# A change to a kernel

A Trainium2 kernel in raw Bass for eight cores. Each change is traced through the code before it is run; then its result is given, and at the end why.

## The inputs

From the reference program:

~~~python
D_MODEL = 1024
BATCH = 4
SEQ = 8192
DEPTH = 1
D_CONV = D_MODEL
CONV_WIDTH = 3
D_POOL = D_MODEL
POOL_WINDOWS = (2, 4, 8, 16)
N_POOL_GROUPS = len(POOL_WINDOWS)
POOL_GROUP = D_POOL // N_POOL_GROUPS
IN_COLS = 3 * D_CONV + D_POOL + 2 * D_MODEL
IN_SPLITS = (D_CONV, 2 * D_CONV, 3 * D_CONV, 3 * D_CONV + D_POOL, 3 * D_CONV + D_POOL + D_MODEL)
N_GROUPS = 8
EXPERTS_PER_GROUP = 8
N_EXPERTS = N_GROUPS * EXPERTS_PER_GROUP
TOP_K = 2
D_EXPERT = 512
MOE_BLOCK = 128
LN_EPS = 1e-5
DEEPNORM_ALPHA = (2.0 * DEPTH) ** 0.25
DEEPNORM_BETA = (8.0 * DEPTH) ** -0.25
N_MOD = 6
def setup_inputs(seed: int = 0) -> dict:
    key = jax.random.key(seed)
    ks = jax.random.split(key, 24)
    L = DEPTH
    beta = DEEPNORM_BETA
    def nrm(k, shape, s):
        return jax.random.normal(k, shape, jnp.float32) * s
    col_scale = jnp.concatenate([
        jnp.full((D_CONV,), beta, jnp.float32), jnp.ones((2 * D_CONV,), jnp.float32),
        jnp.full((D_POOL,), beta, jnp.float32), jnp.ones((2 * D_MODEL,), jnp.float32)])
    return {
        "x": nrm(ks[0], (BATCH, SEQ, D_MODEL), 1.0),
        "c": nrm(ks[1], (BATCH, D_MODEL), 1.0),
        "w_ada": nrm(ks[2], (L, D_MODEL, N_MOD * D_MODEL), 0.1 * D_MODEL ** -0.5),
        "b_ada": nrm(ks[3], (L, N_MOD * D_MODEL), 0.01),
        "w_in": nrm(ks[4], (L, D_MODEL, IN_COLS), D_MODEL ** -0.5) * col_scale,
        "conv_w": nrm(ks[5], (L, CONV_WIDTH, D_CONV), CONV_WIDTH ** -0.5),
        "w_out_conv": nrm(ks[6], (L, D_CONV, D_MODEL), beta * D_CONV ** -0.5),
        "w_pool": nrm(ks[7], (L, N_POOL_GROUPS, POOL_GROUP, POOL_GROUP), beta * POOL_GROUP ** -0.5),
        "pool_scale": 1.0 + nrm(ks[8], (L, D_POOL), 0.1),
        "w_o": nrm(ks[9], (L, D_MODEL, D_MODEL), beta * D_MODEL ** -0.5),
        "ln1_g": 1.0 + nrm(ks[10], (L, D_MODEL), 0.05),
        "ln1_b": nrm(ks[11], (L, D_MODEL), 0.02),
        "w_group": nrm(ks[12], (L, D_MODEL, N_GROUPS), D_MODEL ** -0.5),
        "b_group": nrm(ks[13], (L, N_GROUPS), 0.01),
        "w_router": nrm(ks[14], (L, D_MODEL, N_EXPERTS), D_MODEL ** -0.5),
        "b_router": nrm(ks[15], (L, N_GROUPS, EXPERTS_PER_GROUP), 0.01),
        "w_gate": nrm(ks[16], (L, N_EXPERTS, D_MODEL, D_EXPERT), D_MODEL ** -0.5),
        "w_up": nrm(ks[17], (L, N_EXPERTS, D_MODEL, D_EXPERT), beta * D_MODEL ** -0.5),
        "w_down": nrm(ks[18], (L, N_EXPERTS, D_EXPERT, D_MODEL), beta * D_EXPERT ** -0.5),
        "ln2_g": 1.0 + nrm(ks[19], (L, D_MODEL), 0.05),
        "ln2_b": nrm(ks[20], (L, D_MODEL), 0.02),
    }
~~~

## The kernel

This version passes the check below. Parts that the changes do not touch are left out, as marked.

~~~python
import contextlib
import dataclasses
import numpy as np
import concourse.bass as bass
import concourse.mybir as mybir
from concourse.bass_utils import run_bass_kernel_spmd
F32 = mybir.dt.float32
BF16 = mybir.dt.bfloat16
I32 = mybir.dt.int32
AF = mybir.ActivationFunctionType
ALU = mybir.AluOpType
AX = mybir.AxisListType
NCORES = 8
D = 1024
KD = 8
SEQ = 8192
TOK = 4096
HL = 16
T = 256
NT = TOK // T
NSUB = TOK // 128
NEXP = 64
DEXP = 512
CAP = 256
NBLK = NEXP * CAP // 128
# ... lines 26 to 29 left out
NPRE = 32
# ... lines 31 to 39 left out
def psum_order():
    ring = []
    def mixer(key):
        ring.append((key, mixer.n % 7))
        mixer.n += 1
    mixer.n = 0
    def conv(i, c0):
        mixer(("pv", i, c0))
        mixer(("pc", i, c0))
        mixer(("pb", i, c0))
    def wo(j):
        mixer(("wo", j, 0))
        mixer(("wo", j, 1))
    def route(j):
# ... lines 54 to 60 stand in the diff
            mixer(("hc", 0))
        conv(i, 0)
        if i == 1:
            for hh in range(2):
                mixer(("g1", hh))
            mixer(("rb",))
        if i > 0:
            wo(j0)
        conv(i, 2)
        if i > 0:
            wo(j1)
        if i == 0:
            mixer(("hc", 1))
        conv(i, 4)
        if i > 0:
            route(j0)
        conv(i, 6)
        if i == 0:
            mixer(("hp", 0))
            mixer(("hp", 1))
        mixer(("pp", i, 0))
        mixer(("pp", i, 2))
        if i > 0:
            route(j1)
        mixer(("pp", i, 4))
        mixer(("pp", i, 6))
# ... lines 87 to 98 stand in the diff
    for e in range(-1, NEXP):
        if e + 1 < NEXP:
            for b in range(2):
                for hh in range(2):
                    moe(("xb", (e + 1) * 2 + b, hh))
        if e >= 0:
            for f in range(4):
                moe(("gu", e, f))
            for b in range(2):
                for hh in range(2):
                    moe(("dn", e * 2 + b, hh))
        if e == 4:
            moe(("ad5",))
# ... lines 112 to 119 stand in the diff
        return nc.dram_tensor(name, list(shape), dt, kind="ExternalInput").ap()
    xs = din("xs", [TOK, D])
    xT = din("xT", [NT, 128, KD * T])
    xTh = din("xTh", [128, KD * HL])
    cvec = din("cvec", [128, KD])
    hm = din("hm", [128, 1])
    icnt = din("icnt", [128, 4 * T])
    w_ada = din("w_ada", [24, 128, KD * 256])
# ... lines 128 to 142 left out
    w_gate = din("w_gate", [NEXP, 128, KD * DEXP])
    w_up = din("w_up", [NEXP, 128, KD * DEXP])
    w_down = din("w_down", [NEXP, 128, 4 * D])
    out = nc.dram_tensor("out", [TOK, D], F32, kind="ExternalOutput").ap()
    n_dram = nc.dram_tensor("n_dram", [TOK, D], F32, kind="Internal").ap()
    rows_dram = nc.dram_tensor("rows_dram", [NEXP * CAP, D], F32, kind="Internal").ap()
    tokbuf = nc.dram_tensor("tokbuf", [NEXP * CAP, 1], F32, kind="Internal").ap()
    wgb = nc.dram_tensor("wgb", [NPRE, 128, KD * DEXP], BF16, kind="Internal").ap()
    wub = nc.dram_tensor("wub", [NPRE, 128, KD * DEXP], BF16, kind="Internal").ap()
    wdb = nc.dram_tensor("wdb", [NPRE, 128, 4 * D], BF16, kind="Internal").ap()
    AW = 53150
    with contextlib.ExitStack() as es:
        arena = es.enter_context(nc.sbuf_tensor("arena", [128, AW], F32))
        psb = [es.enter_context(nc.psum_tensor("ps%d" % b, [128, 512], F32))[:, :] for b in range(8)]
        def sem(name):
# ... lines 158 to 164 stand in the diff
            n = min(b, 7)
            count[n] += 1
            use[key] = Use(place[b], mm[n], ev[n], count[n])
        st = {"off": 0}
        def alloc(n, dt=F32):
            words = (n + 1) // 2 if dt == BF16 else n
            words = (words + 1) // 2 * 2
            a = arena[:, st["off"]:st["off"] + words]
            st["off"] += words
            assert st["off"] <= AW, st["off"]
            if dt != F32:
                a = a.bitcast(dt)
            return a[:, 0:n]
        def alloc_pair(n):
# ... lines 179 to 185 stand in the diff
        tokidi = alloc(NSUB, I32)
        tokidf = alloc(NSUB)
        epst = alloc(1)
        cvt = alloc(KD)
        cst = alloc(KD, BF16)
        modT = alloc(48)
        badT = alloc(48)
# ... lines 193 to 203 left out
        brt = alloc(72)
        uTh = alloc(KD * HL, BF16).rearrange("p (k n) -> p k n", k=KD)
        iota8 = alloc(8)
        mhalf = alloc(1)
        mone = alloc(1)
        iota8i = alloc(8, I32)
        S1f = alloc(NSUB)
# ... lines 211 to 217 stand in the diff
        wov = alloc(KD * D, BF16).rearrange("p (k n) -> p k n", k=KD)
        wa = [w.rearrange("p k n -> p (k n)").rearrange("p (q k n) -> p q k n", q=4, k=KD) for w in (wocv, wov)]
        wplv = alloc(4 * 2 * 256, BF16).rearrange("p (g k n) -> p g k n", g=4, k=2)
        wrtv = alloc(KD * 72).rearrange("p (k n) -> p k n", k=KD)
        bc_g1 = alloc(D)
        nTv = alloc(D).rearrange("p (k n) -> p k n", k=KD)
        wp = [t.bitcast(BF16).rearrange("p (k n) -> p k n", k=KD) for t in (nTv.rearrange("p k n -> p (k n)"), bc_g1)]
# ... lines 225 to 248 left out
        sg = [alloc(512), alloc(512)]
        wtmp = arena[:, st["off"] - 1024:st["off"] - 1024 + KD * 72].rearrange("p (k n) -> p k n", k=KD)
        m1b = [alloc(T), alloc(T)]
        m2b = alloc(T)
        lg = alloc(72)
        mx8 = alloc(8)
        gi8 = alloc(8, mybir.dt.uint32)
        gif = alloc(1)
        gsel = alloc(8)
        t9 = alloc(9)
        ex9 = alloc(9)
        sme = alloc(1)
        t64 = alloc(64)
        t64b = alloc(64)
        el = alloc(8)
        em8 = alloc(8)
        ei8 = alloc(8, mybir.dt.uint32)
        eif = alloc(2)
        oh1 = alloc(8)
        oh2 = alloc(8)
# ... lines 269 to 275 stand in the diff
        zer = t1p.rearrange("p c n -> p (c n)")[:, 0:128]
        print("SBUF words of the mixer:", st["off"], "of", AW)
        st["off"] = persist_end
        wexp = []
        for sl in range(3):
            a = alloc(KD * DEXP, BF16)
            b = alloc(KD * DEXP, BF16)
            c = alloc(4 * D, BF16)
            wexp.append((a.rearrange("p (k n) -> p k n", k=KD), b.rearrange("p (k n) -> p k n", k=KD),
                         c.rearrange("p (k n) -> p k n", k=4)))
        xg = [alloc(D) for _ in range(4)]
        xbT = [alloc(KD * CAP, BF16).rearrange("p (k n) -> p k n", k=KD) for _ in range(2)]
        sgt = [alloc(CAP), alloc(CAP)]
        actT = [alloc(4 * CAP, BF16).rearrange("p (k n) -> p k n", k=4) for _ in range(2)]
# ... lines 290 to 329 left out
        zer_ready = sem("zer_ready")
# ... lines 331 to 346 left out
        gm_done = sem("gm_done")
        st_done = sem("st_done")
        mv_done = sem("mv_done")
        rs_done = sem("rs_done")
        nb_done = sem("nb_done")
        n_ready = sem("n_ready")
        n_st = [sem("n_st%d" % s) for s in range(3)]
        rt = sem("rt")
        ex_done = sem("ex_done")
        a12_done = sem("a12_done")
        acc_done = sem("acc_done")
        sc_done = [sem("sc_done%d" % s) for s in range(4)]
        pre_done = sem("pre_done")
        mixer_end = sem("mixer_end")
        tkl_ld = sem("tkl_ld")
        tix_ready = sem("tix_ready")
        xg_zero = sem("xg_zero")
        wexp_ld = [[sem("wexp%s_ld%d" % (m, s)) for m in ("gu", "d")] for s in range(3)]
        wexp_cast = [[sem("wexp%s_cast%d" % (m, s)) for m in ("gu", "d")] for s in range(3)]
        xg_ld = [sem("xg_ld%d" % s) for s in range(4)]
# ... lines 367 to 383 left out
        fmv_done = sem("fmv_done")
        fsd_done = sem("fsd_done")
        frs_done = sem("frs_done")
        fnb_done = sem("fnb_done")
        fn_done = sem("fn_done")
        fg_done = sem("fg_done")
        fo_done = sem("fo_done")
        out_st = [sem("out_st%d" % s) for s in range(NBUF)]
        block = es.enter_context(nc.Block())
        RT = {k: n + 1 for n, k in enumerate((
            "mx8", "gi", "gif", "gsel", "t64", "el", "em8", "ei", "t9", "oh", "aoh_in", "aoh",
            "sme", "den", "w1", "w2", "tt", "sf", "si"))}
        def rtn(j, what):
            return j * len(RT) + RT[what]
        n_stored = [16 * ((NSUB - s + 2) // 3) for s in range(3)]
        @block.tensor
        def _(pe):
            def group(u):
                if u.n > 1:
                    pe.wait_ge(u.ev, u.n - 1)
                return u.ap
            def ada_piece(w, col):
                for cc in range(2):
                    for k in range(KD):
                        ins = pe.matmul(out=psb[7][:, col + cc:col + cc + 1], lhsT=w[:, k, cc * 128:(cc + 1) * 128],
# ... lines 409 to 419 left out
            def inproj_pair(key, i, cidx0):
                u = use[key]
# ... lines 422 to 472 left out
                    pe.wait_ge(h.ev, h.n)
                if j == 0:
                    pe.wait_ge(wrt_ready, 1)
                for k in range(KD):
                    ins = pe.matmul(out=ps, lhsT=nTv[:, k, :], rhs=wrtv[:, k, :], start=(k == 0), stop=(k == KD - 1))
                ins.then_inc(u.mm, 1)
            def route_c(j):
# ... lines 480 to 489 stand in the diff
                pe.wait_ge(win_ld[(32 + e) // 4], 16)
                pe.wait_ge(win_ld[(40 + e) // 4], 16)
                inproj_half(ps[:, 0:256], 32 + e, uTv[i % 2])
                inproj_half(ps[:, 256:512], 40 + e, uTv[i % 2]).then_inc(u.mm, 1)
                u = use["oc", i, e]
                ps = group(u)
                if e == 0:
# ... lines 497 to 515 left out
            for i in range(NT):
                j0, j1 = (i - 1) * 2, (i - 1) * 2 + 1
# ... lines 518 to 522 left out
                if i == 1:
                    for hh in range(2):
# ... lines 525 to 527 left out
                        for kk in range(4):
                            ins = pe.matmul(out=ps[:, kk * 128:(kk + 1) * 128], lhsT=ones, rhs=dgs[:, hh * 4 + kk, :],
# ... lines 530 to 534 left out
                    for k in range(KD):
                        ins = pe.matmul(out=ps[:, 0:72], lhsT=ones, rhs=wtmp[:, k, :], start=(k == 0), stop=(k == KD - 1))
                    ins.then_inc(u.mm, 1)
                if i > 0:
                    project(j0)
                conv(i, 2)
                if i > 0:
                    project(j1)
# ... lines 543 to 545 left out
                if i > 0:
                    route_a(j0)
                conv(i, 6)
                if i == 0:
                    halo_pool(0)
                    halo_pool(1)
                inproj_pair(("pp", i, 0), i, 24)
                if i > 0:
                    route_b(j0)
                inproj_pair(("pp", i, 2), i, 26)
# ... lines 556 to 563 stand in the diff
                for e in range(KD):
                    merge_gates(i, e)
# ... lines 566 to 573 stand in the diff
            for j in (NSUB - 2, NSUB - 1):
                project(j)
            for j in (NSUB - 2, NSUB - 1):
                route_a(j)
                route_b(j)
                route_c(j)
            pe.drain().then_inc(mixer_end, 1)
            def moe_prep(e):
# ... lines 582 to 592 left out
            def moe_ffn(e):
                wg_, wu_, wd_ = wexp[e % 3]
                if e < NPRE:
                    lg_, ld_ = wexp_ld[e % 3]
                    nld = 16 * (e // 3 + 1)
                else:
                    lg_, ld_ = wexp_cast[e % 3]
                    nld = 16 * ((e - NPRE) // 3 + 1)
# ... lines 601 to 650 left out
            for hh in range(2):
                u = use["g2", hh]
                ps = group(u)
                for kk in range(4):
                    kc = hh * 4 + kk
                    pe.wait_ge(dg2_ready, kc + 1)
                    ins = pe.matmul(out=ps[:, kk * 128:(kk + 1) * 128], lhsT=ones, rhs=dgs2[kc % 2], start=True, stop=True)
# ... lines 658 to 661 left out
        def _(a):
# ... lines 663 to 718 left out
            def route_a(j):
                if j > 0:
                    p = use["lg", j - 1]
                    a.wait_ge(p.mm, p.n)
                for hh in range(2):
                    u = use["hT", j, hh]
                    a.wait_ge(u.mm, u.n)
                    a.copy(out=nTv[:, hh * 4:(hh + 1) * 4, :],
                           in_=u.ap.rearrange("p (k n) -> p k n", k=4)).then_inc(u.ev, 1)
            def route_b(j):
                a.wait_ge(rt, rtn(j, "t9"))
                if j > 0:
                    a.wait_ge(rt, rtn(j - 1, "w2"))
                a.activation(out=ex9, in_=t9, func=AF.Exp).then_inc(ex_done, 1)
            def gates(i, e):
                n = i * KD + e
                u = use["gate", i, e]
                if n >= 2:
                    p = use["oc", (n - 2) // KD, (n - 2) % KD]
                    a.wait_ge(p.ev, p.n)
                if i == 1 and e == 0:
                    p = use["rb",]
                    a.wait_ge(p.mm, p.n)
                a.wait_ge(u.mm, u.n)
                a.activation(out=sg[e % 2], in_=u.ap, func=AF.Sigmoid).then_inc(u.ev, 1)
            def rows_bcast(name, dst):
                for hh in range(2):
                    u = use[name, hh]
                    a.wait_ge(u.mm, u.n)
                    a.copy(out=dst[:, hh * 512:(hh + 1) * 512], in_=u.ap).then_inc(u.ev, 1)
            a.wait_ge(small_ld, 8 * 16)
            a.activation(out=cst, in_=cvt, func=AF.Silu).then_inc(cs_ready, 1)
            for i in range(NT):
                j0, j1 = (i - 1) * 2, (i - 1) * 2 + 1
# ... lines 753 to 759 left out
                if i > 0:
                    normalise(j0)
# ... lines 762 to 764 left out
                if i > 0:
                    normalise(j1)
                    route_a(j0)
# ... lines 768 to 772 left out
                if i > 0:
                    route_b(j0)
                pool(i, 2)
                if i > 0:
                    route_a(j1)
                pool(i, 4)
                pool(i, 6)
                if i > 0:
                    route_b(j1)
# ... lines 782 to 829 left out
            def stage1(j):
                b = j % NBUF
                a.wait_ge(r1_ld[b], 16 * (j // NBUF + 1))
                a.activation(out=r1b[b], in_=r1b[b], func=AF.Identity, scale=W1[:, j:j + 1]).then_inc(r1w_done, 1)
# ... lines 834 to 846 left out
        def _(v):
            steps = {"pl": 0}
            def halo_conv(h):
# ... lines 850 to 852 left out
                v.scalar_tensor_tensor(out=zcar[:, h * 8:(h + 1) * 8], in0=u.ap[:, 8:16], scalar=hmt[:, 0:1], in1=hav,
                                       op0=ALU.mult, op1=ALU.mult).then_inc(u.ev, 1)
            def conv(i, c0):
# ... lines 856 to 865 left out
                v.tensor_tensor(out=ztp[:, :, 2:T + 2], in0=u.ap.rearrange("p (c n) -> p c n", c=2), in1=avp,
                                op=ALU.mult).then_inc(u.ev, 1)
                v.wait_ge(u.ev, u.n)
                v.wait_ge(t1_done, q + 1)
                for ii in range(2):
                    c = c0 + ii
                    v.scalar_tensor_tensor(out=t2p[:, ii, :], in0=ztp[:, ii, 1:T + 1],
                                           scalar=cw[:, c * 3 + 1:c * 3 + 2], in1=t1p[:, ii, :],
                                           op0=ALU.mult, op1=ALU.add).then_inc(t2_done, 1)
                for ii in range(2):
                    c = c0 + ii
                    v.wait_ge(t2_done, 2 * q + ii + 1)
                    ins = v.scalar_tensor_tensor(out=t1p[:, ii, :], in0=ztp[:, ii, 0:T], scalar=cw[:, c * 3:c * 3 + 1],
                                                 in1=t2p[:, ii, :], op0=ALU.mult, op1=ALU.add)
# ... lines 880 to 886 left out
                v.tensor_tensor(out=yaTv[:, c0:c0 + 2, :], in0=b.ap.rearrange("p (c n) -> p c n", c=2), in1=t1p,
                                op=ALU.mult).then_inc(b.ev, 1)
            def pool(i, c0):
                q = i * 4 + c0 // 2
                L = T + 15
                gi = c0 // 2
                w = WINS[gi]
# ... lines 894 to 900 left out
                while step < w:
# ... lines 902 to 904 left out
                    v.tensor_tensor(out=nb[:, :, nlo:L], in0=cur[:, :, nlo:L], in1=cur[:, :, nlo - step:L - step],
                                    op=ALU.add).then_inc(pl_step, 1)
# ... lines 907 to 912 left out
                if i == 0:
                    nb = ptm[ti]
                    v.wait_ge(ict_ld, 16)
                    v.tensor_tensor(out=nb[:, :, 15:L], in0=cur[:, :, 15:L],
                                    in1=ict[:, gi * T:(gi + 1) * T].unsqueeze(1).to_broadcast([128, 2, T]),
                                    op=ALU.mult).then_inc(pl_step, 1)
# ... lines 919 to 922 left out
                else:
                    v.scalar_tensor_tensor(out=poTv[:, c0:c0 + 2, :], in0=cur[:, :, 15:L], scalar=1.0 / w,
                                           in1=pbp[:, :, 15:L], op0=ALU.mult, op1=ALU.subtract).then_inc(po_done, 1)
            def residual(j):
                x = xres[j % 3]
                v.wait_ge(xres_ld[j % 3], 16 * (j // 3 + 1))
                for hh in range(2):
# ... lines 930 to 934 left out
                    v.tensor_tensor(out=u.ap, in0=u.ap, in1=bc_g1[:, hh * 512:(hh + 1) * 512],
                                    op=ALU.mult).then_inc(gm_done, 1)
                for hh in range(2):
# ... lines 938 to 940 left out
                    v.scalar_tensor_tensor(out=half, in0=half, scalar=ALPHA, in1=u.ap, op0=ALU.mult,
                                           op1=ALU.add).then_inc(u.ev, 1)
# ... lines 943 to 951 left out
            def route_b(j):
                def done(what):
                    v.wait_ge(rt, rtn(j, what))
                g3 = gsel.unsqueeze(2).to_broadcast([128, 8, 8])
                u = use["lg", j]
                v.wait_ge(u.mm, u.n)
                v.tensor_tensor(out=lg, in0=u.ap, in1=brt, op=ALU.add).then_inc(u.ev, 1)
                v.wait_ge(u.ev, u.n)
                v.max(out=mx8, in_=lg[:, 0:8]).then_inc(rt, 1)
                done("mx8")
                v.max_index(out=gi8, in_max=mx8, in_values=lg[:, 0:8]).then_inc(rt, 1)
                done("gi")
                v.tensor_copy(out=gif, in_=gi8[:, 0:1]).then_inc(rt, 1)
                done("gif")
                if j > 0:
                    v.wait_ge(ex_done, j)
                v.tensor_scalar(out=t9[:, 0:8], in0=lg[:, 0:8], scalar1=mx8[:, 0:1], scalar2=None, op0=ALU.subtract)
                v.tensor_scalar(out=gsel, in0=iota8, scalar1=gif[:, 0:1], scalar2=None, op0=ALU.is_equal).then_inc(rt, 1)
                done("gsel")
                v.tensor_tensor(out=t64.rearrange("p (g e) -> p g e", g=8),
                                in0=lg[:, 8:72].rearrange("p (g e) -> p g e", g=8), in1=g3, op=ALU.mult).then_inc(rt, 1)
                done("t64")
                v.tensor_reduce(out=el, in_=t64.rearrange("p (g e) -> p e g", g=8), axis=AX.X, op=ALU.add).then_inc(rt, 1)
                done("el")
                v.max(out=em8, in_=el).then_inc(rt, 1)
                done("em8")
                v.max_index(out=ei8, in_max=em8, in_values=el).then_inc(rt, 1)
                v.tensor_tensor(out=t9[:, 8:9], in0=em8[:, 1:2], in1=em8[:, 0:1], op=ALU.subtract).then_inc(rt, 1)
                done("ei")
                v.tensor_copy(out=eif, in_=ei8[:, 0:2]).then_inc(rt, 1)
                done("oh")
                if j > 0:
                    p = use["rk", j - 1]
                    v.wait_ge(p.mm, p.n)
                    v.wait_ge(acc_done, j)
                    v.wait_ge(rt, rtn(j - 1, "tt"))
                v.tensor_scalar(out=oh1, in0=iota8, scalar1=eif[:, 0:1], scalar2=None, op0=ALU.is_equal)
                v.tensor_scalar(out=oh2, in0=iota8, scalar1=eif[:, 1:2], scalar2=None, op0=ALU.is_equal).then_inc(rt, 1)
                done("aoh_in")
                v.tensor_tensor(out=A1.rearrange("p (g e) -> p g e", g=8), in0=g3,
                                in1=oh1.unsqueeze(1).to_broadcast([128, 8, 8]), op=ALU.mult)
                v.tensor_tensor(out=A2o.rearrange("p (g e) -> p g e", g=8), in0=g3,
                                in1=oh2.unsqueeze(1).to_broadcast([128, 8, 8]), op=ALU.mult).then_inc(a12_done, 1)
                v.wait_ge(a12_done, j + 1)
                v.tensor_tensor(out=Aoh, in0=A1, in1=A2o, op=ALU.add).then_inc(rt, 1)
            def route_c(j):
                v.wait_ge(ex_done, j + 1)
                v.reduce_sum(out=sme, in_=ex9[:, 0:8], axis=AX.X).then_inc(rt, 1)
                v.wait_ge(rt, rtn(j, "sme"))
                v.scalar_tensor_tensor(out=wA, in0=ex9[:, 8:9], scalar=1.0, in1=sme, op0=ALU.add,
                                       op1=ALU.mult).then_inc(rt, 1)
                v.wait_ge(rt, rtn(j, "den"))
                v.reciprocal(out=W1[:, j:j + 1], in_=wA).then_inc(rt, 1)
                v.wait_ge(rt, rtn(j, "w1"))
# ... lines 1006 to 1012 stand in the diff
                v.tensor_tensor(out=t64b, in0=A2o, in1=RC, op=ALU.mult).then_inc(rt, 1)
                v.wait_ge(rt, rtn(j, "tt"))
                v.reduce_sum(out=S1f[:, j:j + 1], in_=t64, axis=AX.X)
                v.reduce_sum(out=S2f[:, j:j + 1], in_=t64b, axis=AX.X).then_inc(rt, 1)
                v.wait_ge(rt, rtn(j, "sf"))
                if j >= 4:
                    v.wait_ge(sc_done[j % 4], 32 * (j // 4))
                v.tensor_copy(out=s1is[j % 4], in_=S1f[:, j:j + 1])
                v.tensor_copy(out=s2is[j % 4], in_=S2f[:, j:j + 1]).then_inc(rt, 1)
            def merge(i, e):
                u = use["oc", i, e]
                h = use["gate", i, e]
                v.wait_ge(h.ev, h.n)
                v.wait_ge(me_done, i * KD + e)
                v.wait_ge(u.mm, u.n)
                v.tensor_tensor(out=m1b[e % 2], in0=u.ap[:, 0:256], in1=sg[e % 2][:, 0:256], op=ALU.mult)
                v.scalar_tensor_tensor(out=m2b, in0=u.ap[:, 256:512], scalar=psc[:, e:e + 1], in1=sg[e % 2][:, 256:512],
                                       op0=ALU.mult, op1=ALU.mult).then_inc(u.ev, 1)
            v.wait_ge(ada_done, 2)
            v.wait_ge(small_ld, 8 * 16)
            v.tensor_tensor(out=sh1, in0=psb[7][:, 0:8], in1=badT[:, 0:8], op=ALU.add)
            v.scalar_tensor_tensor(out=sc1p, in0=psb[7][:, 8:16], scalar=1.0, in1=badT[:, 8:16], op0=ALU.add,
                                   op1=ALU.add).then_inc(mod1_ready, 1)
            for i in range(NT):
                j0, j1 = (i - 1) * 2, (i - 1) * 2 + 1
# ... lines 1038 to 1040 left out
                if i == 1:
                    v.wait_ge(ada_done, 11)
                    v.tensor_tensor(out=modT[:, 16:40], in0=psb[7][:, 16:40], in1=badT[:, 16:40],
                                    op=ALU.add).then_inc(mod_step, 1)
                    v.wait_ge(mod_step, 1)
                    v.tensor_scalar_add(out=g1p, in0=modT[:, 16:24], scalar1=1.0).then_inc(mod_step, 1)
                    v.scalar_tensor_tensor(out=A2, in0=modT[:, 32:40], scalar=1.0, in1=l1gT, op0=ALU.add, op1=ALU.mult)
                    v.scalar_tensor_tensor(out=B2, in0=modT[:, 32:40], scalar=1.0, in1=l1bT, op0=ALU.add,
                                           op1=ALU.mult).then_inc(mod_step, 1)
# ... lines 1050 to 1054 left out
                    v.tensor_tensor(out=B2, in0=B2, in1=modT[:, 24:32], op=ALU.add).then_inc(mod_step, 1)
# ... lines 1056 to 1068 left out
                    v.tensor_tensor(out=brt, in0=brt, in1=u.ap[:, 0:72], op=ALU.add).then_inc(u.ev, 1)
                    v.wait_ge(u.ev, u.n)
                if i > 0:
                    residual(j0)
                conv(i, 2)
                if i > 0:
                    residual(j1)
                if i == 0:
                    halo_conv(1)
                conv(i, 4)
                conv(i, 6)
                pool(i, 0)
# ... lines 1081 to 1096 stand in the diff
                route_b(j)
                route_c(j)
            v.drain().then_inc(mixer_end, 1)
            def moe_prep(e):
                for b in range(2):
                    blk = e * 2 + b
                    u = use["xb", blk, 1]
                    if e >= 2 and b == 0:
# ... lines 1105 to 1107 left out
                    for kk in range(4):
                        kc = 4 + kk
                        ins = v.tensor_scalar(out=xbT[e % 2][:, kc, b * 128:(b + 1) * 128],
                                              in0=u.ap[:, kk * 128:(kk + 1) * 128], scalar1=A2[:, kc:kc + 1],
                                              scalar2=B2[:, kc:kc + 1], op0=ALU.mult, op1=ALU.add)
                    ins.then_inc(u.ev, 1)
            def moe_ffn(e):
                for f in range(4):
# ... lines 1116 to 1120 left out
                    v.tensor_tensor(out=actT[e % 2][:, f, :], in0=u.ap[:, 256:512], in1=sgt[f % 2],
                                    op=ALU.mult).then_inc(u.ev, 1)
# ... lines 1123 to 1139 left out
            for e in range(NEXP):
# ... lines 1141 to 1143 left out
                if e == 4:
                    u = use["ad5",]
                    v.wait_ge(u.mm, u.n)
                    v.scalar_tensor_tensor(out=g2p, in0=u.ap[:, 0:8], scalar=1.0, in1=badT[:, 40:48], op0=ALU.add,
                                           op1=ALU.add).then_inc(u.ev, 1)
# ... lines 1149 to 1152 left out
            v.tensor_copy(out=S2i, in_=S2f).then_inc(slot_ready, 1)
# ... lines 1154 to 1161 left out
            def stage1(j):
# ... lines 1163 to 1165 left out
                v.scalar_tensor_tensor(out=r2b[b], in0=r2b[b], scalar=W2[:, j:j + 1], in1=r1b[b], op0=ALU.mult,
                                       op1=ALU.add).then_inc(r2w_done, 1)
# ... lines 1168 to 1171 left out
                v.tensor_tensor(out=r2b[b], in0=r2b[b], in1=bc_g2, op=ALU.mult).then_inc(r2g_done, 1)
            def stage2(j):
# ... lines 1174 to 1181 left out
                v.reciprocal(out=rstd2, in_=rstd2).then_inc(frs_done, 1)
                v.wait_ge(frs_done, j + 1)
                v.scalar_tensor_tensor(out=nb2, in0=mvt2[:, 0:1], scalar=-1.0, in1=rstd2, op0=ALU.mult,
                                       op1=ALU.mult).then_inc(fnb_done, 1)
                v.wait_ge(fn_done, j + 1)
                v.tensor_tensor(out=r1b[b], in0=r1b[b], in1=bl2g, op=ALU.mult).then_inc(fg_done, 1)
                v.wait_ge(fg_done, j + 1)
                v.tensor_tensor(out=r1b[b], in0=r1b[b], in1=bl2b, op=ALU.add).then_inc(fo_done, 1)
# ... lines 1190 to 1192 left out
                if j + 1 < NSUB:
                    stage1(j + 1)
                stage2(j)
        @block.gpsimd
        def _(g):
            top = g.to_reg(TOK - 1)
            g.memset(ident, 1.0).then_inc(zer_ready, 1)
# ... lines 1200 to 1210 stand in the diff
            g.memset(Acc, 0.0)
            g.iota(eCi, pattern=[[CAP, 64]], base=0, channel_multiplier=0)
            g.iota(iota8i, pattern=[[1, 8]], base=0, channel_multiplier=0)
            g.iota(tokidi, pattern=[[128, NSUB]], base=0, channel_multiplier=1).then_inc(zer_ready, 1)
            g.wait_ge(zer_ready, 3)
            g.tensor_copy(out=eC, in_=eCi)
            g.tensor_copy(out=iota8, in_=iota8i)
# ... lines 1218 to 1224 left out
                g.dma_start(out=wp[n % 2], in_=w_ada[12 + n].rearrange("p (k n) -> p k n", k=KD)).then_inc(wp_ld[n % 2], 16)
            def modulate(i):
                g.wait_ge(xT_ld, 16 * (i + 1))
                if i >= 2:
                    p = use["gate", i - 2, 7]
                    g.wait_ge(p.mm, p.n)
                for k in range(KD):
# ... lines 1232 to 1241 stand in the diff
                g.wait_ge(u.mm, u.n)
                g.tensor_tensor(out=Acc, in0=Acc, in1=Aoh, op=ALU.add).then_inc(acc_done, 1)
                g.wait_ge(rt, rtn(j, "si"))
                if j == 0:
                    g.wait_ge(tok_init, 16)
                for si in (s1is[j % 4], s2is[j % 4]):
                    g.indirect_dma_start(out=tokbuf, out_offset=bass.IndirectOffsetOnAxis(ap=si, axis=0),
                                         in_=tokidf[:, j:j + 1], in_offset=None).then_inc(sc_done[j % 4], 16)
                g.wait_ge(acc_done, j + 1)
            def rstd_of(j):
                g.wait_ge(mv_done, j + 1)
                g.wait_ge(nb_done, j)
                g.tensor_tensor(out=nmu, in0=mvt[j % 2][:, 0:1], in1=mone, op=ALU.mult)
                g.tensor_tensor(out=vpe, in0=mvt[j % 2][:, 1:2], in1=epst, op=ALU.add).then_inc(rs_done, 1)
# ... lines 1256 to 1260 left out
                g.tensor_tensor(out=nbm[j % 2], in0=nmu, in1=rstd[j % 2], op=ALU.mult).then_inc(nb_done, 1)
            def merge(i, e):
# ... lines 1263 to 1268 left out
                g.tensor_tensor(out=meTv[:, e, :], in0=m1b[e % 2], in1=m2b, op=ALU.add).then_inc(me_done, 1)
# ... lines 1270 to 1274 left out
            g.memset(zer, 1.0e6).then_inc(zer_ready, 1)
# ... lines 1276 to 1283 left out
            for k in range(KD):
                ins = g.tensor_scalar(out=uTh[:, k, :], in0=xhv[:, k, :], scalar1=sc1p[:, k:k + 1], scalar2=sh1[:, k:k + 1],
                                      op0=ALU.mult, op1=ALU.add)
            ins.then_inc(uh_ready, 1)
            modulate(0)
            g.wait_ge(uh_ready, 1)
            for i in range(NT):
# ... lines 1291 to 1302 stand in the diff
                    merge(i, e)
# ... lines 1304 to 1311 stand in the diff
            for j in (NSUB - 2, NSUB - 1):
                rstd_of(j)
            for j in (NSUB - 2, NSUB - 1):
                route_c(j)
            for s in range(4):
                g.wait_ge(sc_done[s], 32 * (NSUB // 4))
            g.wait_ge(pre_done, 16 * 3 * NPRE)
            g.drain().then_inc(mixer_end, 1)
            def load_expert(e):
                for m, (dst, src) in enumerate(zip(wexp[e % 3], (w_gate, w_up, w_down))):
                    g.dma_start(out=dst, in_=src[e].rearrange("p (k n) -> p k n", n=dst.shape[2])).then_inc(wexp_cast[e % 3][m // 2], 16)
            def gather_block(blk):
                g.indirect_dma_start(
                    out=xg[blk % 4], out_offset=None, in_=n_dram,
                    in_offset=bass.IndirectOffsetOnAxis(ap=tix[:, blk:blk + 1], axis=0),
# ... lines 1327 to 1344 left out
            for e in range(NEXP):
                if NPRE <= e + 2 < NEXP:
# ... lines 1347 to 1358 left out
            def load_rows(j):
# ... lines 1360 to 1362 left out
                for r, si, ld in ((r1b, S1i, r1_ld), (r2b, S2i, r2_ld)):
                    g.indirect_dma_start(out=r[b], out_offset=None, in_=rows_dram,
                                         in_offset=bass.IndirectOffsetOnAxis(ap=si[:, j:j + 1], axis=0)
                                         ).then_inc(ld[b], 16)
            def stage1(j):
                b = j % NBUF
                g.wait_ge(nr_ld[b], 16 * (j // NBUF + 1))
                g.tensor_tensor(out=nrb[b], in0=nrb[b], in1=bl1g, op=ALU.mult).then_inc(nrm_done, 1)
                g.wait_ge(nrm_done, j + 1)
                g.tensor_tensor(out=nrb[b], in0=nrb[b], in1=bl1b, op=ALU.add).then_inc(nra_done, 1)
                g.wait_ge(nra_done, j + 1)
                g.wait_ge(r2g_done, j + 1)
                g.tensor_tensor(out=r2b[b], in0=r2b[b], in1=nrb[b], op=ALU.add).then_inc(zs_done, 1)
# ... lines 1376 to 1385 left out
        def _(q):
            for dst, src in ((cvt, cvec), (badT, b_adaT), (l1gT, ln1gT), (l1bT, ln1bT), (cw, cwT), (psc, pscT), (hmt, hm),
                             (brt, b_rt.partition_broadcast(128))):
                q.dma_start(out=dst, in_=src).then_inc(small_ld, 16)
            q.dma_start(out=wrtv, in_=w_rt.rearrange("p (k n) -> p k n", k=KD)).then_inc(wrt_ld, 16)
            q.dma_start(out=ict, in_=icnt).then_inc(ict_ld, 16)
            q.wait_ge(zer_ready, 4)
# ... lines 1393 to 1403 left out
            for i in range(1, NT + 1):
                if i + 1 < NT:
# ... lines 1406 to 1416 left out
            def load_expert(e):
                for m, (dst, src) in enumerate(zip(wexp[e % 3], (wgb, wub, wdb))):
                    q.dma_start(out=dst, in_=src[e].rearrange("p (k n) -> p k n", n=dst.shape[2])).then_inc(wexp_ld[e % 3][m // 2], 16)
# ... lines 1420 to 1425 left out
            for e in range(NEXP):
                if e + 2 < NPRE:
# ... lines 1428 to 1440 left out
            for dst, src in ((bl1g, ln1g), (bl1b, ln1b), (bl2g, ln2g), (bl2b, ln2b)):
                q.dma_start(out=dst, in_=src.partition_broadcast(128)).then_inc(bl_ld, 16)
# ... lines 1443 to 1458 left out
def _prep_inputs(inputs):
# ... lines 1460 to 1466 left out
    w_rt = np.concatenate([f(inputs["w_group"][0]), f(inputs["w_router"][0])], axis=1)
    shared = {
# ... lines 1469 to 1484 left out
        "w_gate": expert(f(inputs["w_gate"][0])),
        "w_up": expert(f(inputs["w_up"][0])),
        "w_down": expert(f(inputs["w_down"][0])),
    }
    in_maps = []
    for r in range(NCORES):
# ... lines 1491 to 1493 left out
        tt = np.arange(T) + t0 + 1
        ic = np.concatenate([1.0 / np.minimum(tt, w) for w in WINS]).astype(np.float32)
# ... lines 1496 to 1498 left out
        m["xT"] = np.ascontiguousarray(xc.reshape(NT, T, KD, 128).transpose(0, 3, 2, 1).reshape(NT, 128, KD * T))
        m["xTh"] = np.ascontiguousarray(halo.reshape(HL, KD, 128).transpose(2, 1, 0).reshape(128, KD * HL))
        m["cvec"] = col(c[b])
        m["hm"] = np.full((128, 1), float(hf), np.float32)
        m["icnt"] = np.ascontiguousarray(np.broadcast_to(ic[None, :], (128, 4 * T)))
        in_maps.append(m)
    return in_maps
def kernel(**inputs):
# ... lines 1507 to 1512 left out
    return np.concatenate(outs, axis=0).reshape(4, SEQ, D)
~~~

## The check

Each version is built for the chip and then run in the instruction-level simulator with its race detector on. The run must end, and the outputs must be finite and agree with the reference within bounds. A version can fail by a data race, a semaphore race, a deadlock, NaN or inf, wrong values, a read of memory that it has not written, or a refusal by the build. The simulator fills memory that was never written with NaN and refuses most reads of bytes that still belong to an earlier tile. The race detector takes semaphore waits and drains, with what follows from them, as order. Queue order serves between TensorE's matmuls and transposes, except in the row-tile case below; on another engine it does not order a compute instruction's write after an earlier compute instruction's read, whatever the distance. It also counts as data races, when nothing orders them, two engines on one PSUM bank and 32-partition quadrant, reads included; two matmuls from different row tiles of one tiling mode into one bank and quadrant; and two Pool instructions in which different Q7 cores both read or both write the same 16 partitions, the cores being counted from each operand's start partition. A wait on an engine's compute instruction covers its earlier compute instructions. Most reads of SBUF or PSUM bytes last written under another tensor's name are refused, padding included.

## Change 1, to the kernel above

~~~diff
--- before.py
+++ after.py
@@ -54,7 +54,6 @@
         mixer(("hT", j, 0))
         mixer(("hT", j, 1))
         ring.append((("lg", j), 7))
-        ring.append((("rk", j), 8))
     for i in range(NT):
         j0, j1 = (i - 1) * 2, (i - 1) * 2 + 1
         if i == 0:
@@ -87,12 +86,15 @@
         for e in range(KD):
             mixer(("gate", i, e))
             mixer(("oc", i, e))
+            if i > 0 and e in (0, 3):
+                mixer(("rk", j0 if e == 0 else j1))
     for j in (NSUB - 2, NSUB - 1):
         wo(j)
     for j in (NSUB - 2, NSUB - 1):
         route(j)
+        mixer(("rk", j))
     def moe(key):
-        ring.append((key, (0, 1, 2, 3, 4, 5, 6, 9)[moe.n % 8]))
+        ring.append((key, (0, 1, 2, 3, 4, 5, 6, 8)[moe.n % 8]))
         moe.n += 1
     moe.n = 0
     moe(("tix",))
@@ -112,8 +114,8 @@
     moe(("g2", 0))
     moe(("g2", 1))
     return ring
-def pre_upto(i):
-    return 0 if i == 0 else (i - 1) * NPRE // (NT - 1)
+PRE_AT = {(i, e): max(0, (i - 1) * KD + e) * 3 * NPRE // ((NT - 1) * KD) if i else 0 for i in range(NT)
+          for e in range(KD + 1)}
 def build_program():
     nc = bass.Bass("TRN2", target_bir_lowering=False)
     def din(name, shape, dt=F32):
@@ -158,7 +160,7 @@
             return es.enter_context(nc.semaphore(name))
         mm = [sem("mm%d" % b) for b in range(8)]
         ev = [sem("ev%d" % b) for b in range(8)]
-        place = psb[:7] + [psb[7][:, 0:72], psb[7][:, 0:64], psb[7]]
+        place = psb[:7] + [psb[7][:, 0:72], psb[7]]
         use = {}
         count = [0] * 8
         for key, b in psum_order():
@@ -179,7 +181,6 @@
             n2 = (n + 1) // 2 * 2
             return alloc(2 * n2).rearrange("p (c n) -> p c n", c=2)[:, :, 0:n]
         ident = alloc(128)
-        ustr = alloc(128)
         ones = alloc(128)
         eC = alloc(64)
         eCi = alloc(64, I32)
@@ -211,7 +212,9 @@
         S2f = alloc(NSUB)
         W1 = alloc(NSUB)
         W2 = alloc(NSUB)
-        Acc = alloc(64)
+        Acc = alloc(64, BF16)
+        ustrb = alloc(128, BF16)
+        onesb = alloc(128, BF16)
         persist_end = st["off"]
         winq = alloc(KD * NCOLS, BF16).rearrange("p (q k n) -> p q k n", q=12, k=KD)
         wocv = alloc(KD * D, BF16).rearrange("p (k n) -> p k n", k=KD)
@@ -269,7 +272,7 @@
         wA = alloc(1)
         A1 = alloc(64)
         A2o = alloc(64)
-        Aoh = alloc(64)
+        Aoh = alloc(64, BF16)
         RC = alloc(64)
         s1is = [alloc(1, I32) for _ in range(4)]
         s2is = [alloc(1, I32) for _ in range(4)]
@@ -480,10 +483,10 @@
                 u = use["rk", j]
                 ps = group(u)
                 pe.wait_ge(rt, rtn(j, "aoh"))
-                pe.matmul(out=ps, lhsT=ustr, rhs=Aoh, start=True, stop=False)
+                pe.matmul(out=ps[:, 0:64], lhsT=ustrb, rhs=Aoh, start=True, stop=False)
                 if j > 0:
                     pe.wait_ge(acc_done, j)
-                pe.matmul(out=ps, lhsT=ones, rhs=Acc, start=False, stop=True).then_inc(u.mm, 1)
+                pe.matmul(out=ps[:, 0:64], lhsT=onesb, rhs=Acc, start=False, stop=True).then_inc(u.mm, 1)
             def merge_gates(i, e):
                 u = use["gate", i, e]
                 ps = group(u)
@@ -556,8 +559,6 @@
                 if i > 0:
                     route_a(j1)
                 inproj_pair(("pp", i, 4), i, 28)
-                if i > 0:
-                    route_c(j0)
                 inproj_pair(("pp", i, 6), i, 30)
                 if i > 0:
                     route_b(j1)
@@ -566,8 +567,8 @@
                     if i == 0:
                         pe.wait_ge(wp_ld[e % 2], 16 * (e // 2 + 1))
                         ada_piece(wp[e % 2], 24 + e * 2).then_inc(ada_done, 1)
-                    if i > 0 and e == 1:
-                        route_c(j1)
+                    if i > 0 and e in (0, 3):
+                        route_c(j0 if e == 0 else j1)
                 if i == 0:
                     pe.wait_ge(wa_ld[1], 32)
                     ada_chunk(wa[1], 2).then_inc(ada_done, 1)
@@ -1006,7 +1007,7 @@
                 v.tensor_tensor(out=W2[:, j:j + 1], in0=ex9[:, 8:9], in1=W1[:, j:j + 1], op=ALU.mult).then_inc(rt, 1)
                 u = use["rk", j]
                 v.wait_ge(u.mm, u.n)
-                v.scalar_tensor_tensor(out=RC, in0=u.ap, scalar=float(CAP - 1), in1=eC, op0=ALU.min,
+                v.scalar_tensor_tensor(out=RC, in0=u.ap[:, 0:64], scalar=float(CAP - 1), in1=eC, op0=ALU.min,
                                        op1=ALU.add).then_inc(u.ev, 1)
                 v.wait_ge(u.ev, u.n)
                 v.tensor_tensor(out=t64, in0=A1, in1=RC, op=ALU.mult)
@@ -1081,16 +1082,14 @@
                 if i > 0:
                     route_b(j0)
                 pool(i, 2)
-                if i > 0:
-                    route_c(j0)
                 pool(i, 4)
                 pool(i, 6)
                 if i > 0:
                     route_b(j1)
                 for e in range(KD):
                     merge(i, e)
-                    if i > 0 and e == 1:
-                        route_c(j1)
+                    if i > 0 and e in (0, 3):
+                        route_c(j0 if e == 0 else j1)
             for j in (NSUB - 2, NSUB - 1):
                 residual(j)
             for j in (NSUB - 2, NSUB - 1):
@@ -1200,11 +1199,12 @@
             g.wait_ge(zer_ready, 1)
             g.affine_select(out=ident, in_=ident, pattern=[[-1, 128]], compare_op=ALU.is_equal, fill=0.0, base=0,
                             channel_multiplier=1)
-            g.memset(ustr, 1.0).then_inc(zer_ready, 1)
+            g.memset(ustrb, 1.0).then_inc(zer_ready, 1)
             g.wait_ge(zer_ready, 2)
-            g.affine_select(out=ustr, in_=ustr, pattern=[[1, 128]], compare_op=ALU.is_gt, fill=0.0, base=0,
+            g.affine_select(out=ustrb, in_=ustrb, pattern=[[1, 128]], compare_op=ALU.is_gt, fill=0.0, base=0,
                             channel_multiplier=-1)
             g.memset(ones, 1.0)
+            g.memset(onesb, 1.0)
             g.memset(epst, EPS)
             g.memset(mhalf, -0.5)
             g.memset(mone, -1.0)
@@ -1232,10 +1232,11 @@
                     ins = g.tensor_scalar(out=uTv[i % 2][:, k, :], in0=xTv[:, k, :], scalar1=sc1p[:, k:k + 1],
                                           scalar2=sh1[:, k:k + 1], op0=ALU.mult, op1=ALU.add)
                 ins.then_inc(u_ready, 1)
-            def precast(e):
-                for dst, src in ((wgb, w_gate), (wub, w_up), (wdb, w_down)):
-                    g.dma_start(out=dst[e].rearrange("p (a n) -> a p n", a=4),
-                                in_=src[e].rearrange("p (a n) -> a p n", a=4)).then_inc(pre_done, 16)
+            def precast(n):
+                dst, src = ((wgb, w_gate), (wub, w_up), (wdb, w_down))[n % 3]
+                g.dma_start(out=dst[n // 3].rearrange("p n -> (p n)").rearrange("(a p n) -> p a n", a=4, p=128),
+                            in_=src[n // 3].rearrange("p n -> (p n)").rearrange("(a p n) -> p a n", a=4, p=128)
+                            ).then_inc(pre_done, 16)
             def route_c(j):
                 g.wait_ge(rt, rtn(j, "aoh"))
                 u = use["rk", j]
@@ -1291,12 +1292,9 @@
                 j0, j1 = (i - 1) * 2, (i - 1) * 2 + 1
                 if i + 1 < NT:
                     modulate(i + 1)
-                for e in range(pre_upto(i), pre_upto(i + 1)):
-                    precast(e)
                 if i > 0:
                     rstd_of(j0)
                     rstd_of(j1)
-                    route_c(j0)
                 for e in range(KD):
                     if i == 0 and e == 0:
                         g.wait_ge(po_done, 4)
@@ -1304,8 +1302,10 @@
                     if i == 0 and e < 6:
                         g.wait_ge(ada_done, 3 + e)
                         load_piece(e + 2)
-                    if i > 0 and e == 1:
-                        route_c(j1)
+                    if i > 0 and e in (0, 3):
+                        route_c(j0 if e == 0 else j1)
+                    for n in range(PRE_AT[i, e], PRE_AT[i, e + 1]):
+                        precast(n)
                 if i == 0:
                     g.wait_ge(ada_done, 11)
                     g.dma_start(out=wov, in_=w_o.rearrange("p (k n) -> p k n", k=KD)).then_inc(wo_ld, 16)
~~~

### Trace

1. The diff, hunk by hunk.
 - psum_order: ("rk", j) leaves place 8 and joins the seven-bank mixer ring, after ("oc", i, 0) for j0 and after ("oc", i, 3) for j1. In the tail it follows each route(j). The moe ring's last entry changes from 9 to 8.
 - pre_upto becomes the table PRE_AT.
 - place loses its 64-column view, so index 8 is now the whole of psb[7].
 - ustr is removed; ustrb and onesb are added in BF16; Acc and Aoh become BF16.
 - TensorE route_c writes ps[:, 0:64] with BF16 operands. Its calls move into the merge loop at e = 0 and e = 3.
 - VectorE route_c reads u.ap[:, 0:64], and its calls move likewise.
 - Pool builds ustrb and onesb. precast takes a matrix number n with a new access pattern. route_c moves, and precast calls sit inside the merge loop.

2. PSUM ring against TensorE order. In trip i, TensorE runs merge_gates(i, e), which takes gate then oc, and then route_c at e = 0 and e = 3. The ring lists gate, oc, rk in that order. In the tail it runs route_a, route_b, route_c for each j, matching hT, hT, lg, rk. group(u) waits for the bank's earlier users through ev, and VectorE's RC instruction carries `.then_inc(u.ev, 1)` for rk. The counts per bank come from the same ring, so placement and use agree.

3. Does place index 8 still resolve? `n = min(b, 7)` gives bank 7, and the list has seven banks, the 72-column view at index 7 and psb[7] at index 8. Mixer lg uses index 7, moe index 8. Both share mm7 and ev7, so the lookup is sound.

4. BF16 operands. Aoh holds 0 or 1. Acc is a per-partition count over at most 32 subtiles, so it stays at or below 32, exact in BF16. ustrb holds 0 and 1. Both matmuls of the group now take BF16 on both sides and write fp32 PSUM. TensorE accepts that.

5. Writers of the new names. `g.memset(ustrb, 1.0).then_inc(zer_ready, 1)` is followed by `g.wait_ge(zer_ready, 2)` and the affine_select, so the fill precedes the selection. onesb is filled before the iota that increments zer_ready and the wait for 3. The rk matmul comes far later, after Pool's u_ready chain and rt. In words, the arena loses 128, gains 64 + 64, and saves 32 on each of Acc and Aoh, so it shrinks.

6. PRE_AT bounds. PRE_AT[0, e] = 0 and PRE_AT[1, 0] = 0. PRE_AT[1, 8] = 8·96 // 120 = 6, equal to PRE_AT[2, 0]. PRE_AT[8, 0] = 56·96 // 120 = 44. PRE_AT[15, 8] = 120·96 // 120 = 96 = 3·NPRE. Each n in 0..95 is issued once and the increments total 16·96, which is what `pre_done` expects as 16·3·NPRE. Source and destination use the same flat reordering, so the contents are unchanged; coverage is complete.

7. Order on VectorE. Before, a trip with i > 0 ran route_b(j0), pool(i, 2), route_c(j0), the remaining pools, route_b(j1), and route_c(j1) at e = 1. So route_c(j0) always preceded route_b(j1). After the change the order is route_b(j0), pools 2, 4 and 6, route_b(j1), merge(i, 0), route_c(j0), merges 1 to 3, route_c(j1). Does anything in route_b(j1) depend on route_c(j0)?

8. The rt numbering. RT has 19 names, and `rtn(j, what)` is j·19 + RT[what]. It assumes that all of j's increments precede any of j + 1's. route_b makes 12: mx8, gi, gif, gsel, t64, el, em8, ei, t9, oh, aoh_in, aoh. route_c makes 7: sme, den, w1, w2, tt, sf, si. Together they make 19, so the constant agrees with the code.

9. First trip, i = 1, j0 = 0, j1 = 1. route_b(0) skips its j > 0 waits, and its own done waits run up to rtn(0, "aoh_in") = 11; it ends with rt = 12. The pools run. route_b(1) then waits for lg of j = 1, adds brt, and issues `v.max(out=mx8, ...).then_inc(rt, 1)`, taking rt to 13. Next is done("mx8"), i.e. `v.wait_ge(rt, rtn(1, "mx8"))`, with threshold 19 + 1 = 20. The seven missing increments belong to route_c(0), which stands later in VectorE's own stream.

10. Can another engine supply those seven? In the printed lines ScalarE waits on rt in route_b for t9 and w2, TensorE waits on rt for aoh, and Pool waits on rt for aoh and si. Each rt increment printed is on a VectorE instruction inside route_b or route_c. VectorE stays at 13 against 20, and no later VectorE instruction can issue past the wait.

11. A second, independent block lies in the same function. For j > 0, route_b has `v.wait_ge(rt, rtn(j - 1, "tt"))`, which for j = 1 asks for 17, the tt of route_c(0). The tt itself could only come from the instruction queued behind it, though `route_b(1)`'s own increments raise the same count. It also asks for `acc_done` ≥ 1, produced by Pool's route_c(0) after Pool's merge(1, 0), which consumes m1b and m2b from VectorE's merge(1, 0), also queued behind. So the cycle exists even apart from the numbering.

12. What the other engines do meanwhile. ScalarE route_b(1) wants rtn(1, "t9") = 28 and stops. TensorE may finish the rk matmul for j = 0, since rt ≥ 12 holds and acc_done is not needed there. Pool stops for want of the merge operands. Nothing here lets a reader through early: rt reaches 13, and the waits of j = 0 at or below 13 are met by their true producers, as route_c(0)'s sme wait is never reached.

13. Weighing. The storage, BF16, bank and precast changes close on their counts. The move of route_c(j0) behind route_b(j1) leaves VectorE waiting at i = 1 for rt = 20 with only 13 obtainable, on every schedule. That precedes any comparison of outputs and any later hazard. The forecast is a deadlock in the second tile of the mixer.

Verdict before the run: it deadlocks (chance of passing: 2 in 100).

### Result

The version deadlocked.

~~~text
DeadlockException: Deadlock detected!
simulate(): machine quiescent with 5 timeline(s) still parked — deadlock:
  Core 0: DVE waits for an instruction of its own.
  Core 0: DVE is stuck at I-23050 (EventSemaphore, just before kernel.py:963): rt (Sem176) is 13 and must be >= 20. DVE I-23051 (MaxIndex, kernel.py:963) would add 1, but comes 1 instruction after this wait, on the same engine; 594 more instructions would add to it.
  Core 0: PE is stuck at I-1615 (EventSemaphore, just before kernel.py:420): ev0 (Sem108) is 9 and must be >= 10. ACT I-18947 (Activation, kernel.py:744) would add 1, but comes 6 instructions after I-18941, where ACT is stuck; 184 more instructions would add to it.
  Core 0: SP is stuck at I-31667 (EventSemaphore, just before kernel.py:1410): n_ready (Sem172) is 2 and must be >= 3. ACT I-18992 (Activation, kernel.py:718) would add 1, but comes 51 instructions after I-18941, where ACT is stuck; 29 more instructions would add to it.
  Core 0: ACT is stuck at I-18941 (EventSemaphore, just before kernel.py:733): rt (Sem176) is 13 and must be >= 28. DVE I-23051 (MaxIndex, kernel.py:963) would add 1, but comes 1 instruction after I-23050, where DVE is stuck; 594 more instructions would add to it.
  Core 0: PL is stuck at I-29797 (EventSemaphore, just before kernel.py:1270): ev1 (Sem109) is 9 and must be >= 10. ACT I-19026 (TensorCopy, kernel.py:700) would add 1, but comes 85 instructions after I-18941, where ACT is stuck; 184 more instructions would add to it.
~~~

## Trying a fix

Steps 9 to 11 found this: DVE holds rt at 13 against 20 inside route_b(1), ahead of route_c(0). ACT's 28 is step 12's. Repair: VectorE route_b(j1) follows route_c(j0); ScalarE's must follow gates(i, 0), which VectorE merge(i, 0) awaits.

~~~diff
--- before.py
+++ after.py
@@ -743,4 +743,6 @@
                 a.wait_ge(u.mm, u.n)
                 a.activation(out=sg[e % 2], in_=u.ap, func=AF.Sigmoid).then_inc(u.ev, 1)
+                if i > 0 and e == 1:
+                    route_b(i * 2 - 1)
             def rows_bcast(name, dst):
                 for hh in range(2):
@@ -779,6 +781,4 @@
                 pool(i, 4)
                 pool(i, 6)
-                if i > 0:
-                    route_b(j1)
                 for e in range(KD):
                     gates(i, e)
@@ -1085,10 +1085,10 @@
                 pool(i, 4)
                 pool(i, 6)
-                if i > 0:
-                    route_b(j1)
                 for e in range(KD):
                     merge(i, e)
                     if i > 0 and e in (0, 3):
                         route_c(j0 if e == 0 else j1)
+                    if i > 0 and e == 0:
+                        route_b(j1)
             for j in (NSUB - 2, NSUB - 1):
                 residual(j)
~~~

VectorE then adds 12 and 7 to rt for each j before the next j. Pool's route_c(j0) needs only merge(i, 0) and si, so acc_done arrives; t9 is produced before merge(i, 1), and ScalarE's exponential precedes route_c(j1) at e = 3. The ring stays as it is, because lg alone uses bank 7 in the routing. The risks are the left-out ScalarE loop, which likely calls gates in order, and a race the deadlock hid. A pass is likely. Chance of passing: 84 in 100.

The patched version passed the check.

The run confirms that the deadlock is gone and that no race or wrong value shows in the simulator; the patched version was not run on a chip. The patch cures the fault. It gives up `route_b(j1)` ahead of the merge loop, on VectorE and ScalarE. Both calls could likely also stand at e = 2 (not run). The listing leaves out the ScalarE merge loop; the patch's context shows only `for e in range(KD):` with `gates(i, e)`, and what follows it was not seen. "needs only merge(i, 0) and si" is false: Pool's `route_c` also has `g.wait_ge(u.mm, u.n)`.

## Why change 1 failed

The rule comes from the message and the code: VectorE cannot pass its own wait, so a count that only its own later instructions can supply must not be asked for ahead of them. Before the change, `route_c(j0)` stood after `pool(i, 2)`, ahead of `route_b(j1)`, and that protected the numbering and the waits on j - 1.

A chip would likely hang too (not run): the Trainium skill's page on debugging hangs lists unsatisfiable semaphore waits as a cause.

The trace in hindsight. Step 9 decided it, and step 12's count for ScalarE is printed too. Step 12's guess that TensorE may finish the rk matmul fits: by the ring, `gate(1, 0)` is bank 0's tenth use and `gate(1, 3)` its eleventh, so a TensorE parked on ev0 ≥ 10 has likely passed `route_c(0)`. Pool's wait for ev1 ≥ 10 fits `oc(1, 0)`, so it likely stands in `merge(1, 0)`. Step 11's second block, the waits on j - 1, was never reached; the patched version keeps those waits and meets them, because `merge(i, 0)`, which Pool's `acc_done` needs, and `route_c(j0)` both come first. The pass bears out, in the simulator, what the trace said of bank order, BF16 operands and precast coverage.

To carry over. When a block is moved past another in one engine's stream, recount every threshold on a semaphore that both increment, and every wait of the overtaking block on what it has overtaken, directly or through another engine.
